# A change to a kernel

A Trainium2 kernel in raw Bass. Each change is traced through the code before it is run; then its result is given, and at the end why.

## The inputs

From the reference program:

~~~python
D_MODEL = 1024
BATCH = 1
SEQ = 256
DEPTH = 2
CHUNK = 64
Q_BLOCK = 128
PLE_DIM = 256
D_FF = 2816
CONV_DIM = 512
CONV_GROUPS = 8
CONV_K = 3
N_HEADS = 8
NOPE_DIM = 128
ROPE_DIM = 64
V_DIM = 128
Q_LORA = 384
KV_LORA = 256
ROPE_THETA = 10000.0
EPS = 1e-6
QK_DIM = NOPE_DIM + ROPE_DIM
ATTN_SCALE = QK_DIM ** -0.5
IN_SPLITS = (CONV_DIM, CONV_DIM, CONV_DIM, Q_LORA, KV_LORA, ROPE_DIM, D_MODEL, D_MODEL)
IN_COLS = sum(IN_SPLITS)
HEAD_DIM = 64
ATTN_WIDTH = D_MODEL // 2
ATTN_HEADS = ATTN_WIDTH // HEAD_DIM
KV_HEADS = 2
GROUP = ATTN_HEADS // KV_HEADS
IDX_HEADS = 16
IDX_DIM = 64
INDEX_TOPK = 256
CONV_WIDTH = D_MODEL // 4
CONV_KERNEL = 31
POOL_WIDTH = D_MODEL // 4
POOL_GROUPS = 4
POOL_GROUP_DIM = POOL_WIDTH // POOL_GROUPS
POOL_WINDOWS = (2, 4, 8, 16)
POOL_PAD = max(POOL_WINDOWS)
MIX_WIDTH = ATTN_WIDTH + CONV_WIDTH + POOL_WIDTH
D_FF_2 = 4 * D_MODEL
ROPE_THETA_2 = 500000.0
ROPE_DIM_2 = HEAD_DIM // 4
MAX_POS_OFFSET = 1024
NORM_EPS = 1e-6
LN_EPS = 1e-5
def setup_inputs(seed=0):
    out = dict(first_inputs(seed))
    for name, value in second_inputs(seed + 1).items():
        if name != "x":
            out[name + "_2"] = value
    return out
def setup_inputs(seed=0):
    import zlib
    import numpy as np
    out = dict(_drawn_inputs(seed))
    spreads = {}
    factors = {'q_norm': 3.255, 'kv_norm': 2.881, 'conv_ln_b_2': 4.396}
    for name, (base, spread) in spreads.items():
        noise = np.random.default_rng([zlib.crc32(name.encode()), seed]).standard_normal(out[name].shape)
        drawn = base * np.exp(spread * noise) if base else spread * noise
        out[name] = __import__('jax').numpy.asarray(drawn.astype(out[name].dtype))
    for name, factor in factors.items():
        out[name] = (out[name] * factor).astype(out[name].dtype)
    return out
~~~

## The kernel

This version passes the check below. Parts that the changes do not touch are left out, as marked.

~~~python
import math
from contextlib import ExitStack
import numpy as np
import concourse.bass as bass
from concourse import mybir
F32 = mybir.dt.float32
F32R = mybir.dt.float32r
I32 = mybir.dt.int32
ALU = mybir.AluOpType
ACT = mybir.ActivationFunctionType
AX_X = mybir.AxisListType.X
P = 128
T = 256
TB = T // P
D = 1024
KD = D // P
# ... lines 17 to 36 left out
HEADS = 8
PAIRS = HEADS // 2
# ... lines 39 to 119 left out
    return (CHUNK_AT[here] + c) % RING
def owner(here, c):
    at = CHUNK_AT[here] + c
    for block, layer in ALL:
        if CHUNK_AT[block, layer] <= at < CHUNK_AT[block, layer] + len(CHUNKS[block]):
            return (block, layer), at - CHUNK_AT[block, layer]
def chunk_shape(here, c):
    (block, _), c = owner(here, c)
    return CHUNKS[block][c]
F1, A1, B1, C1, E1 = 0, 33, 36, 42, 43
D1, GC1, E2 = (E1 + 3, E1 + 4, E1 + 6, E1 + 7), E1 + 5, E1 + 8
W1 = 66
F2 = W1 + 4
P1 = F2 + 32
G1 = F2 + 34
QK2, A2, G2_IN, KV2, P2, Q2, PW2, M2 = 0, 2, 3, 7, 8, 9, 14, 16
# ... lines 136 to 141 stand in the diff
def down_chunk(j):
    return M2 + (2 * j + 4 if j < MLP_STEPS - 3 else MLP_STEPS + j)
U1 = dict(f1=0, a=22, b=25, c=32, e=33, w=84, vec=88, p=89, f2=90, proj=112, gate=116)
UNITS1 = 120
def e_units():
    names = []
    for hp in range(PAIRS):
        names += [(name, hp) for name in ("qn", "qr", "k", "rot", "v")]
        names += [("pt0", hp - 1), ("pt1", hp - 1)] if hp else []
        names += [("gm", hp)]
        names += [("o", hp - 1)] if hp else [("d", 0), ("d", 1)]
        names += [("sc0", hp), ("sc1", hp)] + ([] if hp else [("gc", 1), ("d", 2), ("d", 3)])
    names += [("pt0", PAIRS - 1), ("pt1", PAIRS - 1), ("o", PAIRS - 1), ("gc", 2), ("gc", 3)]
    at = U1["e"] + len(names)
    out = {name: U1["e"] + i for i, name in enumerate(names)}
    out["gc", 0] = U1["c"]
    assert at == U1["w"]
    return out
UE = e_units()
def units_2():
    names = [("qk", 0), ("qk", 1), "a", "g", "kit", ("qit", 0)]
# ... lines 163 to 169 stand in the diff
    names += ["p"] + [("proj", i) for i in range(4)] + [("gate", i) for i in range(4)]
    return {n: i for i, n in enumerate(names)}
U2 = units_2()
UNITS2 = len(U2)
assert UNITS1 % WORK == 0 and UNITS2 % WORK == 0
class Signal:
    def __init__(self, sem, one, two, tokens=0, before=0, between=0):
        self.sem, self.tokens = sem, tokens
        self.names = {1: one if isinstance(one, list) else None, 2: two if isinstance(two, list) else None}
        self.per = {1: len(one) if isinstance(one, list) else one, 2: len(two) if isinstance(two, list) else two}
        self.base = {0: 0, 1: before, 15: before + DEPTH * self.per[1]}
        self.base[2] = self.base[15] + between
        self.base[3] = self.base[2] + DEPTH * self.per[2]
        self.made = {1: 0, 2: 0}
    def after(self, here, event):
        block, layer = here
# ... lines 186 to 189 left out
    def at(self, here, event):
        return self.sem, self.after(here, event)
    def event(self, here, name):
        names = self.names[here[0]]
        at = self.made[here[0]]
# ... lines 195 to 200 left out
        self.per = {1: one, 2: two}
# ... lines 202 to 204 left out
    def at(self, here, unit):
        block, layer = here
        return self.of(unit), (self.base[block] + layer * self.per.get(block, 0) + unit) // WORK + 2
def heads_of(name):
    return [(name, h) for h in range(HEADS)]
def build(nc, ins, out):
    with ExitStack() as ctx:
        def sb(name, shape, dt=F32):
            return ctx.enter_context(nc.sbuf_tensor(name, shape, dt))
        def semaphore(name):
            return ctx.enter_context(nc.semaphore(name))
# ... lines 216 to 232 left out
        ka = sb("ka", [P, 2, 3, T], F32R)
        kb = sb("kb", [P, 2, 3, T], F32R)
# ... lines 235 to 306 left out
        py = cut(fa, 5788, 2, T)
        taps = (cs[:, 0:2, :], cs[:, 2:4, :], av)
        sq_pre = cut(fa, 4156, KD, T)
        idx = fa[:, 6300:6684]
# ... lines 311 to 318 left out
        qih, qil = cut(ra, 2048, 2, 2, T), cut(ra, 3072, 2, 2, T)
        qh, ql = cut(ra, 4096, 4, T), cut(ra, 5120, 4, T)
# ... lines 321 to 328 left out
        acc = ctx.enter_context(nc.psum_tensor("acc", [P, NB, 512], F32))
        work = ctx.enter_context(nc.psum_tensor("work", [P, WORK, 512], F32))
        sums = acc[:, 0, :].rearrange("p (a t) -> p a t", a=2)
# ... lines 332 to 335 left out
        def bank(unit):
            return work[:, unit % WORK, :]
# ... lines 338 to 343 left out
        unit_ready = Signal(semaphore("unit_ready"), UNITS1, UNITS2, before=4)
# ... lines 345 to 349 left out
        dot_ready = Signal(semaphore("dot_ready"), 0, 12)
        relu_done = Signal(semaphore("relu_done"), 0, 12)
        dot_taken = Signal(semaphore("dot_taken"), 0, 12)
# ... lines 353 to 379 left out
        part_2 += [("pt", 0), "pool"] + [("pt", hd) for hd in range(1, 6)] + ["ota", ("pt", 6), ("pt", 7), "otb", "ly", "pw", "p"]
# ... lines 381 to 385 left out
        vec_out = Signal(semaphore("vec_out"),
# ... lines 387 to 392 left out
                         + [x for hd in range(HEADS) for x in [("rinv", hd)] + ([("max", hd + 2)] if hd + 2 < HEADS else [])
# ... lines 394 to 488 left out
        def norm_rows(engine, name, layer, at, n, lead=False, slot=0):
# ... lines 490 to 504 left out
        def _(sp):
            for half in range(2):
                at = slice(half * 512, half * 512 + 512)
                sp.dma_start(x_sb[:, :, at], ins["x"][0, :, at].rearrange("(b p) d -> p b d", p=P)).then_inc(x_full[half], 16)
            def load(block, layer, c):
# ... lines 510 to 513 left out
                if at >= RAWS:
                    sp.wait_ge(lo_done.sem, at - RAWS + 1)
                    sp.sem_inc(slots_free, 1)
                sp.dma_start(dst, src).then_inc(raw_full[at % RAWS], 16)
            def rows_2(layer):
                at = DEPTH + layer
                def rows(*args, **more):
                    norm_rows(sp, *args, **more)
                rows("norm_mix_pre_2", layer, V2_PRE, 8, slot=at)
                rows("norm_mix_post_2", layer, V2_MIXPOST, 8, slot=at)
                rows("norm_mlp_pre_2", layer, V2_MLPPRE, 8, slot=at)
                rows("norm_mlp_post_2", layer, V2_MLPPOST, 8, slot=at)
                rows("conv_dw_2", layer, V2_DW, 62, lead=True, slot=at)
                rows("conv_b_2", layer, V2_CB, 2, slot=at)
                rows("conv_ln_g_2", layer, V2_LG, 2, slot=at)
                rows("conv_ln_b_2", layer, V2_LB, 2, slot=at)
                rows("pool_scale_2", layer, V2_PS, 2, slot=at)
# ... lines 531 to 534 left out
            for layer in range(DEPTH):
                here = (1, layer)
                if layer:
                    sp.wait_ge(*unit_taken.at((1, layer - 1), U1["p"]))
                    sp.sem_inc(slots_free, 1)
# ... lines 540 to 544 left out
                else:
                    sp.wait_ge(vec_ready.sem, 3)
                    sp.sem_inc(slots_free, 1)
# ... lines 548 to 551 left out
            for layer in range(DEPTH):
# ... lines 553 to 555 left out
                sp.sem_inc(slots_free, 1)
# ... lines 557 to 560 left out
                sp.sem_inc(slots_free, 1)
# ... lines 562 to 565 left out
            for i, (tb, at, n) in enumerate(parts):
# ... lines 567 to 576 left out
        def _(gp):
            gp.memset(vrow[:, :, :], 0.0).then_inc(start_rows, 1)
            gp.memset(pw[:, :, :], 0.0)
            gp.memset(ka[:, :, :, :].bitcast(F32), 0.0)
            gp.memset(kb[:, :, :, :].bitcast(F32), 0.0)
            gp.memset(vp[:, :, :, :, :].bitcast(F32), 0.0)
            gp.memset(zero_r[:, :].bitcast(F32), 0.0).then_inc(zeroed, 1)
            for i, name in enumerate(("positions", "positions_2")):
                gp.dma_start(fa[:, 7176 + 256 * i:7432 + 256 * i].bitcast(I32),
                             ins[name].to_broadcast([P, T])).then_inc(start_full, 16)
            for layer in range(DEPTH):
# ... lines 588 to 600 left out
                gp.sem_inc(gp_turn, 1)
# ... lines 602 to 608 left out
                gp.sem_inc(gp_turn, 1)
# ... lines 610 to 613 left out
                for i, (dst, src) in enumerate(sums_of):
                    gp.wait_ge(pool_step.sem, pool_step.after(here, 2 * i))
                    by, rows = 2 ** i, slice(64 * (i % 2), 64 * (i % 2) + 64)
# ... lines 617 to 619 left out
                    gp.tensor_tensor(py[rows, i // 2, :], dst[rows, i // 2, POOL_PAD:], rcnt[rows, i // 2, :],
# ... lines 621 to 626 left out
        def _(act):
# ... lines 628 to 719 left out
            for layer in range(DEPTH):
# ... lines 721 to 754 left out
                act.activation(ka[0:64, 0, 0, :], kr1[0:64, :], ACT.Copy)
                act.activation(kb[64:128, 0, 0, :], kr1[0:64, :], ACT.Copy).then_inc(part_hi.event(here, "kr"), 1)
# ... lines 757 to 764 left out
                def probs_hi(hp):
                    for hd in range(2):
                        u = UE[f"pt{hd}", hp]
                        hi_of_unit(here, u, (f"pt{hd}", hp), pth[:, hd, :], bank(u)[:, 0:384])
                def output_hi(hp):
                    hi_of_unit(here, UE["o", hp], ("o", hp), oh, bank2(UE["o", hp]))
                for hp in range(PAIRS):
# ... lines 772 to 793 left out
                    for hd in range(2):
                        act.wait_ge(vec_out.sem, vec_out.after(here, ("max", 2 * hp + hd)))
                        for tb, (a, n) in enumerate(((0, P), (P, T))):
# ... lines 797 to 866 left out
            for layer in range(DEPTH):
# ... lines 868 to 877 left out
                def relus(c):
                    for i in range(3):
                        act.wait_ge(*dot_ready.at(here, 3 * c + i))
                        act.activation(acc[:, 1 + i, :], acc[:, 1 + i, :], ACT.Relu).then_inc(relu_done.sem, 1)
# ... lines 882 to 899 left out
                def pe_taps():
                    act.wait_ge(*pe_taps_done.at(here, 0))
                    act.wait_ge(*tap_added.at(here, LAST_TAP - 3))
                    act.activation(taps[(LAST_TAP - 1) % 3], acc[:, 3, :].rearrange("p (a t) -> p a t", a=2),
                                   ACT.Copy).then_inc(taps_made.sem, 1)
                def index_queries(c):
                    hi_of_unit(here, U2["qit", c], ("qit", c), qih[:, c % 2, :, :], bank2(U2["qit", c]))
# ... lines 907 to 921 left out
                act.activation(ka[0:64, 0, 2, :], bank(U2["kit"])[0:64, 0:T], ACT.Copy)
                act.activation(kb[64:128, 0, 2, :], bank(U2["kit"])[64:128, 0:T], ACT.Copy).then_inc(part_hi.event(here, "kit"), 1)
# ... lines 924 to 966 left out
                act.activation(ka[0:64, 0, 0:2, :], bank2(U2["kt"])[0:64, :, :], ACT.Copy)
                act.activation(kb[64:128, 0, 0:2, :], bank2(U2["kt"])[64:128, :, :], ACT.Copy).then_inc(part_hi.event(here, "kt"), 1)
                hi_of_unit(here, U2["qt", 0], ("qt", 0), qh[:, 0:2, :], bank2(U2["qt", 0]))
# ... lines 970 to 973 left out
                hi_of_unit(here, U2["qt", 1], ("qt", 1), qh[:, 2:4, :], bank2(U2["qt", 1]))
                def exps(hd):
                    act.wait_ge(*vec_out.at(here, ("max", hd)))
                    for tb, (a, n) in enumerate(((0, P), (P, T))):
# ... lines 978 to 991 left out
                for hd in range(HEADS):
                    if hd + 1 < HEADS:
                        exps(hd + 1)
                    u = U2["pt", hd]
                    hi_of_unit(here, u, ("pt", hd), pt2h[:, hd % 2, :], bank(u)[:, 0:384])
# ... lines 997 to 1023 left out
                output(HEADS - 1)
# ... lines 1025 to 1038 left out
                def squares_of_acc(first):
                    for b in range(NB):
                        act.wait_ge(*acc_done.at(here, first + b))
                        src = acc[:, b, :].rearrange("p (a t) -> p a t", a=2)
# ... lines 1043 to 1092 left out
                if layer == DEPTH - 1:
                    act.wait_ge(last_half, 1)
                    act.activation(gate[:, 3, 0, :], acc[:, 1, 0:T], ACT.Sigmoid).then_inc(last_half, 1)
# ... lines 1096 to 1104 left out
        def _(v):
            made = [0]
            def chain(here, *instructions):
                instructions[-1].then_inc(step, 1)
                made[0] += 1
                v.wait_ge(step, made[0])
# ... lines 1111 to 1147 left out
            def norm_lo(here, n, gain, banks=range(NB), x=None, rows=None):
                hi, lo = x or (xh, xl)
                for k in rows or range(2 * banks[0], 2 * banks[-1] + 2):
# ... lines 1151 to 1156 left out
            def fold(here, event):
                v.wait_ge(*sq_ready.at(here, event + NB - 1))
                chain(here, v.tensor_tensor(sq[:, 0:4, :], sq[:, 0:4, :], sq[:, 4:8, :], ALU.add))
                chain(here, v.tensor_tensor(sq[:, 0:2, :], sq[:, 0:2, :], sq[:, 2:4, :], ALU.add))
# ... lines 1161 to 1168 left out
            def ffn(here, f, u, name, use, following, x=None, third=None):
# ... lines 1170 to 1199 left out
                for b in range(NB):
                    v.wait_ge(acc_done.sem, acc_done.after(here, use * NB + b))
                    v.scalar_tensor_tensor(h[:, 2 * b:2 * b + 2, :], acc[:, b, :].rearrange("p (a t) -> p a t", a=2), 0.5,
# ... lines 1203 to 1211 left out
            def masked_scores(here, unit, slot, s, bias, scale, name, how=ALU.add):
# ... lines 1213 to 1216 left out
                for tb, (a, n) in enumerate(((0, P), (P, T))):
# ... lines 1218 to 1220 left out
            def normalised(here, slot, p, name):
                v.wait_ge(act_out.sem, act_out.after(here, ("exp", name)))
                chain(here, v.reciprocal(small[:, 20 + 2 * slot:22 + 2 * slot], small[:, 16 + 2 * slot:18 + 2 * slot]))
                for tb, (a, n) in enumerate(((0, P), (P, T))):
# ... lines 1225 to 1227 left out
            for i in range(WORK):
                v.sem_inc(unit_taken.of(i), 1)
            v.sem_inc(acc_taken.sem, NB)
            start = (0, 0)
            def rope_angles():
# ... lines 1233 to 1235 left out
                chain(start, v.tensor_copy(turns[:, 0, :], pos[:, 0:T]), v.tensor_copy(turns[:, 1, :], pos[:, T:2 * T]))
                for i in range(2):
                    last = v.tensor_scalar(cs[:, 2 * i, :], turns[:, i, :], consts[:, C_COL + i:C_COL + i + 1], None, ALU.mult)
                chain(start, last)
# ... lines 1240 to 1242 left out
                chain(start, v.tensor_scalar(turns, a0, 1.0 / TWO_PI, magic, ALU.mult, ALU.add))
                chain(start, v.tensor_scalar(turns, turns, magic, None, ALU.subtract))
                for part in TWO_PI_PARTS:
                    chain(start, v.scalar_tensor_tensor(a0, turns, -part, a0, ALU.mult, ALU.add))
                chain(start, v.tensor_scalar(a1, a0, PI_BELOW, -PI_BELOW, ALU.min, ALU.max))
                chain(start, v.tensor_scalar(a0, a0, TWO_PI / 4, None, ALU.add))
                chain(start, v.tensor_scalar(turns, a0, PI_BELOW, TWO_PI, ALU.is_gt, ALU.mult))
                chain(start, v.tensor_tensor(a0, a0, turns, ALU.subtract))
# ... lines 1251 to 1256 left out
            v.tensor_copy(vecs[:, 0, :], acc[:, 1, 0:P]).then_inc(vec_ready.sem, 1)
            cos1, sin1 = (cs[:, i, :] for i in range(2))
            for layer in range(DEPTH):
# ... lines 1260 to 1283 left out
                chain(here, v.memset(z[:, :, 0:2], 0.0))
# ... lines 1285 to 1292 left out
                chain(here, v.tensor_tensor(kr1, kr1, kr2, ALU.add))
# ... lines 1294 to 1307 left out
                v.tensor_tensor(ka[0:64, 1, 0, :], kr1[0:64, :], ka[0:64, 0, 0, :].bitcast(F32), ALU.subtract)
                v.tensor_tensor(kb[64:128, 1, 0, :], kr1[0:64, :], ka[0:64, 0, 0, :].bitcast(F32), ALU.subtract).then_inc(
                    part_lo.event(here, "kr"), 1)
                for i in range(2, 4):
# ... lines 1312 to 1314 left out
                    chain(here, v.tensor_tensor(z[:, t:t + 2, 2:2 + T], z[:, t:t + 2, 2:2 + T], cg[:, t:t + 2, :], ALU.mult))
                    next_lo(here, B1 + i)
                for j in range(3):
# ... lines 1318 to 1323 left out
                    chain(here, last)
# ... lines 1325 to 1332 left out
                def conv_gate(i):
                    v.wait_ge(act_out.sem, act_out.after(here, ("gconv", i)))
                    chain(here, v.tensor_tensor(merged[:, 2 * i:2 * i + 2, :], merged[:, 2 * i:2 * i + 2, :],
# ... lines 1336 to 1346 left out
                def probs_lo(hp):
                    for hd in range(2):
                        u = UE[f"pt{hd}", hp]
                        lo_of_unit(here, u, (f"pt{hd}", hp), ptl[:, hd, :], bank(u)[:, 0:384], pth[:, hd, :])
# ... lines 1351 to 1353 left out
                for hp in range(PAIRS):
# ... lines 1355 to 1389 left out
                    for hd in range(2):
                        masked_scores(here, UE[f"sc{hd}", hp], hd, s_sb, mask1, SCALE1, 2 * hp + hd)
# ... lines 1392 to 1413 left out
                for b in range(NB):
                    v.wait_ge(acc_done.sem, acc_done.after(here, NB + b))
                    v.tensor_tensor(mt[:, b, :, :], acc[:, b, :].rearrange("p (a t) -> p a t", a=2),
# ... lines 1417 to 1453 left out
                if layer == DEPTH - 1:
                    final = vecs[:, 1, V1_FINAL:V1_FINAL + KD]
                    v.memset(joint[:, 24:25], EPS * EPS)
                    chain(here, v.tensor_tensor(joint[:, 0:8], final, vecs[:, 2, V2_PRE:V2_PRE + KD], ALU.mult),
                          v.tensor_tensor(joint[:, 16:24], final, final, ALU.mult))
                    chain(here, v.tensor_scalar(joint[:, 16:24], joint[:, 16:24], EPS, None, ALU.add))
# ... lines 1460 to 1465 left out
                def gate_product(i):
                    v.wait_ge(act_out.sem, act_out.after(here, ("gate", i)))
                    chain(here, v.tensor_tensor(gate[:, i, :, :], gate[:, i, :, :], pp[:, 2 * i:2 * i + 2, :], ALU.mult))
# ... lines 1469 to 1500 left out
            for layer in range(DEPTH):
                here = (2, layer)
                def rope(view, heads, name):
                    n = (P, TB, heads, 16)
                    a, b = (x[:, 0:TB * heads * 16].rearrange("p (a b n) -> p a b n", a=TB, b=heads) for x in (rope_a, rope_b))
                    cos, sin = (rope_cs[:, i, :, :].rearrange("p (a o) n -> p a o n", o=1) for i in range(2))
                    v.tensor_tensor(a, view[:, :, :, 0:16], cos.to_broadcast(n), ALU.mult)
                    v.tensor_tensor(b[:, :, :, 0:8], view[:, :, :, 8:16], sin[:, :, :, 0:8].to_broadcast([P, TB, heads, 8]), ALU.mult)
                    chain(here, v.tensor_tensor(b[:, :, :, 8:16], view[:, :, :, 0:8],
                                                sin[:, :, :, 8:16].to_broadcast([P, TB, heads, 8]), ALU.mult))
                    v.tensor_tensor(view[:, :, :, 0:16], a, b, ALU.add).then_inc(vec_out.event(here, ("rope", name)), 1)
                def rope_unit(unit, name, heads=4):
                    ready(here, U2[unit])
                    rope(bank2(U2[unit])[:, :, 0:heads * 64].rearrange("p a (b n) -> p a b n", b=heads), heads, name)
                def index_queries(c):
                    u = U2["qit", c]
                    lo_of_unit(here, u, ("qit", c), qil[:, c % 2, :, :], bank2(u), qih[:, c % 2, :, :])
                def final_norm(banks):
                    for b in banks:
                        for k in (2 * b, 2 * b + 1):
                            last = v.scalar_tensor_tensor(h[:, k, :], h[:, k, :], column((1, 1), V1_FINAL + k),
# ... lines 1522 to 1539 stand in the diff
                        last = v.scalar_tensor_tensor(vp[:, 1, tb, :, 64:128],
                                                      bank2(U2["kv"])[:, tb, P:2 * P].rearrange("p (g n) -> p g n", g=2),
                                                      rstd_col[:, tb:tb + 1], vp[:, 0, tb, :, 64:128].bitcast(F32),
                                                      ALU.mult, ALU.subtract)
                    last.then_inc(unit_taken.of(U2["kv"]), 1)
                next_lo(here, QK2)
                v.wait_ge(*col_ready.at(here, 0))
                chain(here, v.reciprocal(rstd_col, std_col))
                for tb in range(TB):
                    ready(here, U2["qk", tb])
                    last = v.tensor_scalar(wi[:, tb, :], bank(U2["qk", tb])[:, 320:336], rstd_col[:, tb:tb + 1], IDX_SCALE,
                                           ALU.mult, ALU.mult)
                chain(here, last)
                rope(work[:, U2["qk", 0] % WORK:U2["qk", 0] % WORK + 2, 0:320].rearrange("p a (b n) -> p a b n", b=5), 5, "qk")
                if layer == 0:
                    v.wait_ge(std_ready.sem, std_ready.after(mid, 0))
                    v.reciprocal(rstd[:, 0, :], std[:, 0, :]).then_inc(rstd_ready.sem, 1)
# ... lines 1557 to 1569 left out
                v.tensor_tensor(ka[0:64, 1, 2, :], kit[0:64, 0:T], ka[0:64, 0, 2, :].bitcast(F32), ALU.subtract)
                v.tensor_tensor(kb[64:128, 1, 2, :], kit[64:128, 0:T], kb[64:128, 0, 2, :].bitcast(F32), ALU.subtract).then_inc(
# ... lines 1572 to 1585 left out
                chain(here, v.tensor_tensor(work_a, idx, causal, ALU.add))
                def keys_lo():
                    v.wait_ge(part_hi.sem, part_hi.after(here, "kt"))
                    kt = bank2(U2["kt"])
                    v.tensor_tensor(ka[0:64, 1, 0:2, :], kt[0:64, :, :], ka[0:64, 0, 0:2, :].bitcast(F32), ALU.subtract)
                    v.tensor_tensor(kb[64:128, 1, 0:2, :], kt[64:128, :, :], kb[64:128, 0, 0:2, :].bitcast(F32), ALU.subtract).then_inc(
                        unit_taken.of(U2["kt"]), 1)
                def queries_lo(i):
                    u = U2["qt", i]
                    lo_of_unit(here, u, ("qt", i), ql[:, 2 * i:2 * i + 2, :], bank2(u), qh[:, 2 * i:2 * i + 2, :])
                src, dst = work_a, work_b
                for r in range(TOPK // 8):
                    spans = [(slice(P * tb, P * tb + P * (tb + 1)), small[:, 64 + 8 * tb:72 + 8 * tb]) for tb in range(TB)]
                    for span, top in spans:
                        last = v.max(top, src[:, span])
                    chain(here, last)
# ... lines 1602 to 1614 left out
                    chain(here, v.memset(small[:, 26:27], 0.0))
                    src, dst = dst, src
                chain(here, v.scalar_tensor_tensor(idx, work_a, PICKED, causal, ALU.subtract, ALU.subtract))
# ... lines 1618 to 1627 left out
                for hd in range(2):
                    masked_scores(here, U2["sc", hd], hd % 2, s2_sb, idx, SCALE2, hd, ALU.subtract)
                queries_lo(1)
                lo_part(here, "pooly", pyl, py, pyh)
                for hd in range(HEADS):
                    rinv(hd)
                    u = U2["pt", hd]
                    if hd + 2 < HEADS:
                        masked_scores(here, U2["sc", hd + 2], hd % 2, s2_sb, idx, SCALE2, hd + 2, ALU.subtract)
                    lo_of_unit(here, u, ("pt", hd), pt2l[:, hd % 2, :], bank(u)[:, 0:384], pt2h[:, hd % 2, :])
# ... lines 1638 to 1655 left out
                    if hd == 6:
# ... lines 1657 to 1660 left out
                        v.sem_inc(unit_taken.of(U2["mean"]), 1)
# ... lines 1662 to 1676 left out
                def copy_of_acc(squares, b):
                    v.wait_ge(*sq_ready.at(here, squares + b))
                    v.tensor_copy(ob[:, 2 * b:2 * b + 2, :], acc[:, b, :].rearrange("p (a t) -> p a t", a=2)).then_inc(
                        acc_taken.sem, 1)
                def fold_of_three(squares):
                    for b in range(1, NB - 1):
                        v.wait_ge(*sq_ready.at(here, squares + b))
                        chain(here, v.tensor_tensor(sq[:, 0:2, :], sq[:, 0:2, :], sq[:, 2 * b:2 * b + 2, :], ALU.add))
                    v.tensor_tensor(sq[:, 0, :], sq[:, 0, :], sq[:, 1, :], ALU.add).then_inc(post_folded.sem, 1)
                def post_norm(name, squares, gain, following, x=None):
# ... lines 1687 to 1702 left out
                    chain(here, scaled_row(0))
                    v.tensor_tensor(h[:, 0, :], h[:, 0, :], ob[:, 0, :], ALU.add).then_inc(first_row.sem, 1)
                    scaled_bank_done(scaled_row(1))
                    norm_lo(here, *following, rows=(0,), x=x)
                    wait_scaled()
                    v.tensor_tensor(h[:, 1, :], h[:, 1, :], ob[:, 1, :], ALU.add).then_inc(h_new.sem, 1)
                    for b in range(1, NB):
# ... lines 1710 to 1715 left out
                        norm_lo(here, *following, rows=(1,) if b == 1 else (2 * b - 2, 2 * b - 1), x=x)
# ... lines 1717 to 1719 left out
                    if name == "mixpost":
                        v.sem_inc(unit_taken.of(U2["mix"]), 1)
# ... lines 1722 to 1766 left out
                def gated_half(a, ready_at):
                    v.wait_ge(*ready_at)
                    chain(here, v.tensor_tensor(gate[:, 3, a, :], gate[:, 3, a, :], pp2[:, 6 + a, :], ALU.mult))
                    return v.tensor_tensor(h[:, 6 + a, :], h[:, 6 + a, :], gate[:, 3, a, :], ALU.add)
                for i in range(2, 4):
# ... lines 1772 to 1777 left out
                    if layer == DEPTH - 1 and i == 2:
                        for tb in range(TB):
                            v.wait_ge(out_ready, tb + 1)
                            v.tensor_copy(out_sb[:, tb, 0:512], acc[:, 2 * tb, :]).then_inc(out_rows, 1)
                        v.wait_ge(out_ready, 3)
                        v.tensor_copy(out_sb[:, :, 512:768], acc[:, 3, :].rearrange("p (a t) -> p a t", a=2)).then_inc(out_rows, 1)
                next_lo(here, G2 + 4)
                if layer < DEPTH - 1:
                    fold((2, 1), 0)
            v.wait_ge(out_ready, 4)
            v.tensor_copy(out_sb[:, 0, 768:1024], acc[:, 1, 0:T]).then_inc(out_rows, 1)
        @block_ctx.tensor
        def _(pe):
            def free(here, unit):
                pe.wait_ge(*unit_taken.at(here, unit - WORK))
            def weights(here, c):
                pe.wait_ge(lo_done.sem, lo_done.after(here, c))
                return w_hi[:, ring(here, c), :], w_lo[:, ring(here, c), :]
            def product(dst, pairs, start=True, stop=True, group=True):
                for i, ((ah, al), (bh, bl)) in enumerate(pairs):
                    pe.matmul(dst, ah, bh, start=start and i == 0, stop=False, skip_group_check=not group)
# ... lines 1799 to 1804 stand in the diff
                    pe.matmul(dst, zero_r[:, :], rot_r[:, :, :].rearrange("p a b -> p (a b)"), start=True, stop=True,
                              skip_group_check=True)
            def tiles(pair, *index):
                return pair[0][index], pair[1][index]
            def columns(w, at, n=P):
                return w[0][:, at:at + n], w[1][:, at:at + n]
            everything = slice(None)
            def project(here, c, unit, depth=KD, cols=256, x=None, first=0, n=2):
                x = x or (xh, xl)
                free(here, unit)
                w = weights(here, c)
                for m in range(n):
                    last = product(bank2(unit)[:, m, :], [(columns(w, k * cols + (first + m) * P), tiles(x, everything, k, everything))
                                                          for k in range(depth)])
                last.then_inc(unit_ready.sem, 1)
            def halves(here, c, unit, between, x=None):
                x = x or (xh, xl)
                free(here, unit)
# ... lines 1823 to 1828 left out
                for m in range(2):
# ... lines 1830 to 1833 left out
                    last = product(bank2(unit)[:, m, :], [(columns(w, k * 256 + m * P), tiles(x, everything, k, everything))
                                                          for k in range(KD)])
                last.then_inc(unit_ready.sem, 1)
            def pair(here, c, units, wait, name=None, norm=None, n=(2, 2), x=None, idle=0):
                x = x or (xh, xl)
                for u in units:
                    free(here, u)
                w = [weights(here, c + i) for i in range(len(units))]
                warm(bank2(units[0])[:, 0, :], idle)
                for k in range(KD):
                    wait(k)
                    for i, u in enumerate(units):
                        for m in range(n[i]):
                            last = product(bank2(u)[:, m, :], [(columns(w[i], k * 256 + m * P), tiles(x, everything, k, everything))],
# ... lines 1848 to 1852 left out
            def pair_by_halves(here, c, units, wait, name, norm):
                w = [None, None]
                def rows_of_unit(i, ks):
                    if w[i] is None:
                        free(here, units[i])
                        w[i] = weights(here, c + i)
                    for k in ks:
                        wait(k)
                        for m in range(2):
                            last = product(bank2(units[i])[:, m, :],
# ... lines 1863 to 1872 left out
                halves(here, c + 2, units[1] + 1, lambda: summed(here, name, norm))
# ... lines 1874 to 1897 left out
            def accumulate(here, c, x, done=None, first=False, banks=range(NB), half=None):
                if half is not None:
                    pe.wait_ge(wide_half, half)
# ... lines 1901 to 1903 left out
                for b in banks:
                    for a in range(2):
                        last = product(acc[:, b, a * T:a * T + T],
# ... lines 1907 to 1914 left out
            def ffn(here, f, u, n, name, use, before_last=None):
                last = f + (33 if before_last is not None else 32)
                e = 0 if use == 0 else FF_STEPS
                if (f, here) == (F1, (1, 0)):
                    free(here, u)
                    for _ in range(16):
                        pe.matmul(bank2(u)[:, 0, 0:P], zero_r[:, :], zero_r[:, :], start=True, stop=True, skip_group_check=True)
                    pe.wait_ge(first_lo, 1)
                    w = w_hi[:, 0, :], w_lo[:, 0, :]
                    for k in range(KD):
# ... lines 1925 to 1927 left out
                        for m in range(2):
                            done = product(bank2(u)[:, m, :], [(columns(w, k * 256 + m * P), tiles((xh, xl), everything, k, everything))],
# ... lines 1930 to 1954 left out
            for b in range(NB):
                pe.wait_ge(x_full[b // 2], 16)
                free(start, b)
# ... lines 1958 to 1962 left out
            flip(acc[:, 1, 0:P], vrow[:, 0, :]).then_inc(vec_ready.sem, 1)
            pe.wait_ge(zeroed, 1)
            for layer in range(DEPTH):
# ... lines 1966 to 1972 left out
                free(here, unit)
# ... lines 1974 to 1984 left out
                def probs(hp):
                    for hd in range(2):
                        u = UE[f"pt{hd}", hp]
                        free(here, u)
# ... lines 1989 to 1992 left out
                def output(hp):
                    u = UE["o", hp]
                    free(here, u)
                    for hd in range(2):
                        pe.wait_ge(*unit_taken.at(here, UE[f"pt{hd}", hp]))
                        values = [(vh[:, hp % 2, kt, hd * P:hd * P + P], vl[:, hp % 2, kt, hd * P:hd * P + P]) for kt in range(TB)]
                        product(bank2(u)[:, hd, :], [(values[0], (pth[:, hd, 0:T], ptl[:, hd, 0:T]))], stop=False)
                        last = product(bank2(u)[:, hd, P:T], [(values[1], (pth[:, hd, T:384], ptl[:, hd, T:384]))], start=False)
# ... lines 2001 to 2004 left out
                for hp in range(PAIRS):
# ... lines 2006 to 2008 left out
                    free(here, u)
                    w = weights(here, c + 1)
                    for hd in range(2):
                        last = product(bank2(u)[:, hd, :],
# ... lines 2013 to 2016 left out
                    free(here, u)
# ... lines 2018 to 2020 left out
                    free(here, u)
                    for tb in range(TB):
                        last = product(
                            bank2(u)[:, tb, :],
                            [(tiles(latent, everything, 3 + k, slice(tb * P, tb * P + P)),
# ... lines 2026 to 2042 left out
                    for hd in range(2):
                        u = UE[f"sc{hd}", hp]
                        free(here, u)
                        kr = (ka, kb)[hd]
                        for tb, at in ((0, 0), (1, P)):
                            n, queries = P * (tb + 1), slice(tb * P, tb * P + P)
                            last = product(bank(u)[:, at:at + n],
                                           [((qnh[:, hd, queries], qnl[:, hd, queries]), (knh[:, hd, 0:n], knl[:, hd, 0:n])),
                                            ((qrh[:, queries], qrl[:, queries]), (kr[:, 0, 0, 0:n], kr[:, 1, 0, 0:n]))])
# ... lines 2052 to 2073 left out
                free(here, U1["vec"])
# ... lines 2075 to 2084 left out
                free(here, U1["p"])
# ... lines 2086 to 2098 left out
            for layer in range(DEPTH):
                here = (2, layer)
                for tb in range(TB):
                    free(here, U2["qk", tb])
                w = [weights(here, QK2)]
                for k in range(KD):
# ... lines 2105 to 2107 left out
                    for tb in range(TB):
                        last = product(bank(U2["qk", tb])[:, 0:336], [(tiles((xh, xl), everything, k, slice(tb * P, tb * P + P)),
# ... lines 2110 to 2113 left out
                halves(here, A2, U2["a"], lambda: summed(here, "pre" if layer else "scale", 0, by_token=True))
                def token_half(c, unit, tb, w):
                    return product(bank2(U2[unit])[:, tb, :], [(tiles((xh, xl), everything, k, slice(tb * P, tb * P + P)),
                                                                columns(w, k * 256, 256)) for k in range(KD)])
                def by_token(c, unit, between=None):
                    free(here, U2[unit])
                    w = weights(here, c)
                    for tb in range(TB):
                        if tb and between is not None:
                            between()
                        last = token_half(c, unit, tb, w)
                    last.then_inc(unit_ready.sem, 1)
                def turned(unit, src, n=2):
                    free(here, U2[unit])
                    for t in range(n):
                        for tb in range(TB):
                            last = flip(bank2(U2[unit])[:, t, tb * P:tb * P + P], src[:, tb, t * P:t * P + P])
# ... lines 2131 to 2147 stand in the diff
                turned(("qit", 0), tm[:, 0, :, :])
                for c in range(1, 4):
                    by_token(QI2[c], ("qi", c))
                    if c == 1:
                        pe.wait_ge(*unit_taken.at(here, U2["kit"]))
                    dots(c - 1)
                    pe.wait_ge(*unit_taken.at(here, U2["qi", c]))
                    turned(("qit", c), tm[:, c % 2, :, :])
                by_token(KV2, "kv")
                dots(3)
                if layer == 0:
                    summed_by_bank(here, 0, sums[:, 0, :], sum_ready.event(here, "pre"), sq_pre)
                project(here, P2, U2["pool"])
                by_token(Q2, ("q", 0))
                pe.wait_ge(*part_hi.at(here, "kd"))
                turned("kt", kd)
                def first_queries():
                    pe.wait_ge(*unit_taken.at(here, U2["q", 0]))
                    turned(("qt", 0), tm[:, 0, :, :])
                by_token(Q2 + 1, ("q", 1), first_queries)
                parts_left = [(j, k) for j in PE_TAPS for k in range(2)]
                def some_parts(n):
                    for j, k in [parts_left.pop(0) for _ in range(n)]:
                        last = pe.matmul(acc[:, 3, k * T:k * T + T], diags[2 * (j - LAST_TAP) + k], yp[:, k, j:j + T],
                                         start=(j, k) == (LAST_TAP, 0), stop=j == CONV_K2 - 1, skip_group_check=True)
                    if not parts_left:
                        last.then_inc(pe_taps_done.sem, 1)
                pe.wait_ge(*dot_taken.at(here, 11))
                pe.wait_ge(*diag_made.at(here, 0))
# ... lines 2177 to 2191 stand in the diff
                    pe.wait_ge(*act_out.at(here, ("exp", hd)))
                    for a in range(3):
                        last = flip(bank(u)[:, a * P:a * P + P], p2_sb[:, hd % 2, a * P:a * P + P])
                    last.then_inc(unit_ready.sem, 1)
                def output(hd):
                    u = U2["out", hd]
                    free(here, u)
                    pe.wait_ge(*unit_taken.at(here, U2["pt", hd]))
                    slot, g = hd % 2, hd // 4
                    values = [(vp[:, 0, kt, g, 64:128], vp[:, 1, kt, g, 64:128]) for kt in range(TB)]
                    product(bank(u)[:, 0:64], [((pt2h[:, slot, 0:P], pt2l[:, slot, 0:P]), values[0])])
                    last = product(bank(u)[:, 64:128], [((pt2h[:, slot, P:T], pt2l[:, slot, P:T]), values[0]),
                                                        ((pt2h[:, slot, T:384], pt2l[:, slot, T:384]), values[1])])
                    last.then_inc(unit_ready.sem, 1)
                def sum_of(unit, src):
                    free(here, U2[unit])
                    for k in range(2):
                        last = pe.matmul(bank(U2[unit])[:, 0:T], ones, src[:, k, :], start=k == 0, stop=k == 1)
                    last.then_inc(unit_ready.sem, 1)
                pe.wait_ge(*unit_taken.at(here, U2["kt"]))
                pe.wait_ge(*unit_taken.at(here, U2["kv"]))
                pe.wait_ge(*unit_taken.at(here, U2["qt", 0]))
                def rows(at):
# ... lines 2215 to 2228 stand in the diff
                    if hd:
                        output(hd - 1)
                    if 1 < hd < 6:
                        if hd == 2:
                            pe.wait_ge(*dot_taken.at(here, 11))
                            for k in range(2):
                                pe.wait_ge(*unit_taken.at(here, U2["poolw", k]))
                        if hd == 5:
                            pe.wait_ge(*taps_made.at(here, len(SENT_TAPS) - 1))
                        accumulate(here, WO2_POOL, rows(6), first=True, banks=(hd - 2,), half=2 * layer + 1 if hd < 4 else None)
                    if hd == 0:
                        pe.wait_ge(*part_lo.at(here, "poolw"))
                        pe.wait_ge(*part_lo.at(here, "pooly"))
                        for k in range(2):
                            u = U2["poolw", k]
                            free(here, u)
                            product(bank(u)[:, 0:T], [((pwh[:, k, :], pwl[:, k, :]), (pyh[:, k, :], pyl[:, k, :]))]).then_inc(
# ... lines 2246 to 2252 left out
                    if hd > 5:
                        pe.wait_ge(*unit_taken.at(here, U2["ota"]))
                        accumulate(here, WO2_LOW, rows(0), banks=(hd - 6,), half=2 * layer + 2)
                pe.wait_ge(*sq_ready.at(here, NB))
                sum_of("var", ln_s)
                output(HEADS - 1)
                accumulate(here, WO2_LOW, rows(0), banks=(2,))
                pe.wait_ge(*unit_taken.at(here, U2["out", HEADS - 1]))
                turned("otb", ot[1])
                accumulate(here, WO2_LOW, rows(0), banks=(3,))
                pe.wait_ge(*unit_taken.at(here, U2["otb"]))
                accumulate(here, WO2_HIGH, rows(2), banks=range(2))
                pe.wait_ge(*part_lo.at(here, "ly"))
                project(here, PW2, U2["pw"], depth=2, x=(lyh, lyl))
                accumulate(here, WO2_HIGH, rows(2), banks=range(2, NB))
                pe.wait_ge(*unit_taken.at(here, U2["pw"]))
                free(here, U2["mix"])
                def sum_by_token(dst, event, norm):
                    pe.wait_ge(*sq_ready.at(here, event + NB - 1))
                    for k in (KD - 2, KD - 1, 0):
                        if k == 0:
                            pe.wait_ge(*post_folded.at(here, norm))
                        for tb in range(TB):
                            last = pe.matmul(dst[:, tb:tb + 1], sq[:, k, tb * P:tb * P + P], ones[:, 0:1],
                                             start=k == KD - 2 and tb == 0, stop=k == 0, skip_group_check=True)
# ... lines 2278 to 2283 left out
                accumulate(here, WO2_CONV, rows(4), done=0)
                free(here, U2["up", 0])
# ... lines 2286 to 2299 left out
                free(here, u)
# ... lines 2301 to 2327 left out
            for tb in range(TB):
                token_rows(acc[:, 2 * tb, :], tb, 0, 4).then_inc(out_ready, 1)
            def third_quarter():
                pe.wait_ge(h_new.sem, h_new.after(end, -2))
                for tb in range(TB):
                    last = token_rows(acc[:, 3, tb * T:tb * T + T], tb, 4, 2)
                last.then_inc(out_ready, 1)
            w = weights(here, G2 + 4)
            rows = [tiles((gh, gl), everything, k, everything) for k in range(KD)]
            product(acc[:, 1, 0:T], [(columns(w, k * 256), rows[k]) for k in range(KD)]).then_inc(last_half, 1)
            third_quarter()
            free(here, U2["gate", 3])
            product(bank(U2["gate", 3])[:, 0:T], [(columns(w, k * 256 + P), rows[k]) for k in range(KD)]).then_inc(
# ... lines 2341 to 2343 left out
            flip(acc[:, 1, 0:P], h[:, 6, 0:P])
            flip(bank(U2["gate", 0])[:, 0:P], h[:, 6, P:T])
            pe.wait_ge(h_new.sem, h_new.after(end, -1))
            flip(acc[:, 1, P:T], h[:, 7, 0:P]).then_inc(out_ready, 1)
            flip(bank(U2["gate", 0])[:, P:T], h[:, 7, P:T]).then_inc(out_ready, 1)
def constants():
    c = np.zeros((P, C_WIDTH), np.float32)
    c[:, C_ID:C_ID + P] = np.eye(P)
    for at, width, half in ((C_R1, 64, 32), (C_R2, 64, 8)):
        for p in range(P):
            if p % width < half:
                c[p + half, at + p] = -1.0
            elif p % width < 2 * half:
                c[p - half, at + p] = 1.0
# ... lines 2358 to 2394 left out
~~~

## The check

Each version is built for the chip and then run in the instruction-level simulator with its race detector on. The run must end, and the outputs must be finite and agree with the reference within bounds. A version can fail by a data race, a semaphore race, a deadlock, NaN or inf, wrong values, a read of memory that it has not written, or a refusal by the build. The simulator fills memory that was never written with NaN and refuses most reads of bytes that still belong to an earlier tile. The race detector takes semaphore waits and drains, with what follows from them, as order. Queue order serves between TensorE's matmuls and transposes, except in the row-tile case below; on another engine it does not order a compute instruction's write after an earlier compute instruction's read, whatever the distance. It also counts as data races, when nothing orders them, two engines on one PSUM bank and 32-partition quadrant, reads included; two matmuls from different row tiles of one tiling mode into one bank and quadrant; and two Pool instructions in which different Q7 cores both read or both write the same 16 partitions, the cores being counted from each operand's start partition. A wait on an engine's compute instruction covers its earlier compute instructions. Most reads of SBUF or PSUM bytes last written under another tensor's name are refused, padding included.

## Change 1, to the kernel above

~~~diff
--- before.py
+++ after.py
@@ -136,6 +136,8 @@
 QI2 = (None, 4, 5, 6)
 WO2_POOL, WO2_LOW, WO2_HIGH, WO2_CONV = 11, 12, 13, 15
 INDEX_HEADS = (12, 0, 4, 8)
+DOTS_LATE = ((1, 0), (2, 0), (2, 256), (3, 0))
+DOTS_EARLY = ((1, 256), (3, 256), (1, 384), (3, 384))
 G2 = M2 + 32
 def up_chunk(j):
     return M2 + (2 * j - 3 if j >= 3 else j)
@@ -163,7 +165,7 @@
     names += [("qi", 1), ("qit", 1), ("qi", 2), ("qit", 2), ("qi", 3), ("qit", 3), "kv", "pool"]
     names += [("q", 0), "kt", ("qt", 0), ("q", 1), ("sc", 0), ("sc", 1), ("qt", 1)]
     for hd in range(HEADS):
-        names += [("pt", hd)] + ([("sc", hd + 2)] if hd + 2 < HEADS else []) + ([("out", hd - 1)] if hd else [])
+        names += [("pt", hd)] + ([("sc", hd + 2), ("sc", hd + 3)] if hd % 2 == 0 and hd + 2 < HEADS else []) + ([("out", hd - 1)] if hd else [])
         names += {0: [("poolw", 0), ("poolw", 1)], 5: ["ota"], 6: ["mean"]}.get(hd, [])
     names += ["var", ("out", HEADS - 1), "otb", "pw", "mix"]
     names += [("up", j) for j in range(MLP_STEPS)]
@@ -1522,18 +1524,17 @@
                                                           rstd[:, 1, :], ALU.mult, ALU.mult)
                         last.then_inc(h_new.sem, 1)
                 def weighted(c):
-                    for i in range(3):
-                        v.wait_ge(*relu_done.at(here, 3 * c + i))
-                        n, dst, tb = (T, idx[:, P:384], 1) if i < 2 else (P, idx[:, 0:P], 0)
-                        for g in range(512 // n):
-                            hd = INDEX_HEADS[c] + (2 * i if i < 2 else 0) + g
-                            src = acc[:, 1 + i, g * n:g * n + n]
-                            if c == 0 and g == 0 and i != 1:
+                    v.wait_ge(*relu_done.at(here, 3 * c + 2))
+                    for g in range(4):
+                        hd = INDEX_HEADS[c] + g
+                        for n, dst, tb, (b, x) in ((T, idx[:, P:384], 1, DOTS_LATE[g]), (P, idx[:, 0:P], 0, DOTS_EARLY[g])):
+                            src = acc[:, b, x:x + n]
+                            if c == 0 and g == 0:
                                 last = v.tensor_scalar(dst, src, wi[:, tb, hd:hd + 1], None, ALU.mult)
                             else:
                                 last = v.scalar_tensor_tensor(dst, src, wi[:, tb, hd:hd + 1], dst, ALU.mult, ALU.add)
-                            chain(here, last)
-                        v.sem_inc(dot_taken.sem, 1)
+                        chain(here, last)
+                    v.sem_inc(dot_taken.sem, 3)
                 def values_lo():
                     v.wait_ge(part_hi.sem, part_hi.after(here, "kd"))
                     for tb in range(TB):
@@ -1799,6 +1800,13 @@
                     pe.matmul(dst, ah, bl, start=False, stop=False, skip_group_check=not group)
                     last = pe.matmul(dst, al, bh, start=False, stop=stop and i == len(pairs) - 1,
                                      skip_group_check=not group)
+                return last
+            def side_by_side(dsts, queries, keys):
+                for i, (a, b) in enumerate(((0, 0), (0, 1), (1, 0))):
+                    for half in range(2):
+                        rows = slice(64 * half, 64 * half + 64)
+                        last = pe.matmul(dsts[half], queries[a][rows], keys[half][b][rows], start=i == 0, stop=i == 2,
+                                         tile_position=(64 * half, 0), skip_group_check=True)
                 return last
             def warm(dst, n):
                 for _ in range(n):
@@ -2131,17 +2139,14 @@
                     last.then_inc(unit_ready.sem, 1)
                 def dots(c):
                     pe.wait_ge(*unit_taken.at(here, U2["qit", c]))
-                    for i in range(3):
-                        if c:
-                            pe.wait_ge(*dot_taken.at(here, 3 * (c - 1) + i))
-                        n, queries, heads = (T, slice(P, T), 2) if i < 2 else (P, slice(0, P), 4)
-                        for g in range(heads):
-                            tile = i if i < 2 else g // 2
-                            keys = (ka, kb)[g % 2]
-                            last = product(acc[:, 1 + i, g * n:g * n + n],
-                                           [((qih[:, c % 2, tile, queries], qil[:, c % 2, tile, queries]),
-                                             (keys[:, 0, 2, 0:n], keys[:, 1, 2, 0:n]))])
-                        last.then_inc(dot_ready.sem, 1)
+                    if c:
+                        pe.wait_ge(*dot_taken.at(here, 3 * c - 1))
+                    for n, queries, at in ((T, slice(P, T), DOTS_LATE), (P, slice(0, P), DOTS_EARLY)):
+                        for tile in range(2):
+                            last = side_by_side([acc[:, b, x:x + n] for b, x in at[2 * tile:2 * tile + 2]],
+                                                (qih[:, c % 2, tile, queries], qil[:, c % 2, tile, queries]),
+                                                [(keys[:, 0, 2, 0:n], keys[:, 1, 2, 0:n]) for keys in (ka, kb)])
+                    last.then_inc(dot_ready.sem, 3)
                 project(here, G2_IN, U2["g"])
                 pe.wait_ge(*unit_taken.at(here, U2["qk", 1]))
                 turned("kit", kd, 1)
@@ -2177,15 +2182,15 @@
                 pe.wait_ge(*vec_out.at(here, "glu"))
                 some_parts(3)
                 def scores(hd):
-                    u = U2["sc", hd]
-                    free(here, u)
-                    keys = (ka, kb)[hd % 2]
+                    units = [U2["sc", hd + half] for half in range(2)]
+                    for u in units:
+                        free(here, u)
                     for tb, at in ((0, 0), (1, P)):
                         n, queries = P * (tb + 1), slice(tb * P, tb * P + P)
-                        last = product(bank(u)[:, at:at + n],
-                                       [((qh[:, hd // 2, queries], ql[:, hd // 2, queries]),
-                                         (keys[:, 0, hd // 4, 0:n], keys[:, 1, hd // 4, 0:n]))])
-                    last.then_inc(unit_ready.sem, 1)
+                        last = side_by_side([bank(u)[:, at:at + n] for u in units],
+                                            (qh[:, hd // 2, queries], ql[:, hd // 2, queries]),
+                                            [(keys[:, 0, hd // 4, 0:n], keys[:, 1, hd // 4, 0:n]) for keys in (ka, kb)])
+                    last.then_inc(unit_ready.sem, 2)
                 def probs(hd):
                     u = U2["pt", hd]
                     free(here, u)
@@ -2215,14 +2220,13 @@
                     return xh[:, at:at + 2, :], xl[:, at:at + 2, :]
                 some_parts(1)
                 scores(0)
-                scores(1)
                 pe.wait_ge(*unit_taken.at(here, U2["q", 1]))
                 turned(("qt", 1), tm[:, 1, :, :])
                 for hd in range(HEADS):
                     if hd < 2:
                         some_parts(3 - 2 * hd)
                     probs(hd)
-                    if hd + 2 < HEADS:
+                    if hd % 2 == 0 and hd + 2 < HEADS:
                         if hd == 2:
                             pe.wait_ge(*unit_taken.at(here, U2["qt", 1]))
                         scores(hd + 2)
~~~

### Trace

1. The diff, hunk by hunk.
 - New tuples `DOTS_LATE` and `DOTS_EARLY`: (acc bank, column) for each of four index heads.
 - `units_2`: the `sc` units come in pairs at even `hd`; this touches the unit numbers and `work` banks.
 - `weighted` (vector): one wait on `relu_done`, event 3c+2; a loop over four heads; one `dot_taken` increment of 3.
 - `side_by_side` (tensor): matmuls over partitions 0-63 and 64-127, `tile_position` (0,0) and (64,0).
 - `dots`: one `dot_taken` wait, acc banks 1-3 through `side_by_side`, `dot_ready` +3.
 - `scores`: two units per call, `unit_ready` +2.
 - The head loop: `scores(1)` goes, and `scores(hd + 2)` runs only at even `hd`.

2. Columns of the new layout. Late heads (n=256): bank 1 [0:256], bank 2 [0:256], bank 2 [256:512], bank 3 [0:256]. Early heads (n=128): bank 1 [256:384] and [384:512], bank 3 [256:384] and [384:512]. The ranges are disjoint, and all three banks are full, so `relus` reads only written columns of `acc[:, 1 + i, :]`.

3. Unit numbering. For hd = 0..5 the old list gave one `sc` each; the new one gives two at hd = 0, 2, 4, six again, so `UNITS2` is unchanged. With sc0 at 0: sc1 1, qt1 2, pt0 3, sc2 4, sc3 5, poolw 6 and 7, pt1 8, out0 9, pt2 10, sc4 11, sc5 12, out1 13, pt3 14, out2 15, pt4 16, sc6 17, sc7 18. Tensor issue order: `scores(0)`, qt1, pt0, `scores(2)`, poolw, pt1, out0, pt2, `scores(4)`, out1. It matches, so a +2 at the end of each pair keeps the running count equal to the unit number.

4. Can the early second score unit deadlock? Taking `WORK` as 4 (eight banks less the four of acc), sc3 needs sc1 taken, sc5 needs pt1 (8) taken, sc7 needs pt3 (14) taken. Vector at hd=1 runs `masked_scores(... hd + 2)` for head 3, whose unit 5 is already issued, then `lo_of_unit` for pt1. The scalar engine's `exps(2)` needs max 2, made by vector at hd=0. At hd=3 vector uses sc5, issued at tensor's hd=2. No cycle appears in the printed lines.

5. Query readiness. `scores(2)` uses `qh[:, 1, ...]`, filled by qt0; `scores(4)` uses index 2 and comes after the retained wait on `("qt", 1)` at hd=2. `scores(6)` at hd=4 follows it. `scores(0)` follows the qt0 wait. This closes.

6. Does cutting to 64 rows lose a term? `ka` holds keys in partitions 0-63 and zeros elsewhere from the memset; `kb` holds them in 64-127. `keys[half][b][rows]` takes `ka` at 0-63 and `kb` at 64-127, with the query of the same partitions. The omitted products were zeros. The operand starts 0 and 64 agree with the tile positions (the Trainium skill's TensorE page asks for that match). The three terms hh, hl, lh are kept.

7. `weighted`. At c=0 the wait is for relu event 2, so all three banks are rectified. For g=0 late goes to `idx[:, P:384]` from bank 1, early to `idx[:, 0:P]`; both are `tensor_scalar` when c == 0. For g=1..3 they accumulate. The two destinations of one g are disjoint, and `chain` increments on the second and waits, which covers the first. Head numbers: tile = g // 2, half = g % 2 on both sides, matching `at[2 * tile:2 * tile + 2]`. The `dot_taken` +3 comes after the last chain; totals 3, 6, 9, 12 meet the tensor waits on events 2, 5, 8 and the later wait on 11.

8. `dot_ready` +3 on the last matmul. Does it cover the other row tile? The TensorE page says matmuls start and end in program order, and the check lets a wait on an engine's instruction cover its earlier ones. The scalar engine's three waits per chunk are then met at once. A completion increment of 2 or 3 on an engine instruction is not something the printed lines did before; the Bass rules speak of increments of 1 for compute, and `v.sem_inc` already takes `NB`. Nothing printed shows a refusal, so it remains a small risk.

9. Are two row tiles put in one bank in `scores`? Half 0 goes to the bank of unit sc(hd), half 1 to that of sc(hd+1), adjacent units, so different banks. Both column blocks (0 and 128) keep the same half on the same bank. No crossing inside a call.

10. The same question for `dots`. Early pass: tile 0 takes heads 0 and 1, banks 1 and 3; tile 1 takes heads 2 and 3, banks 1 and 3. Half 0 is always bank 1 and half 1 bank 3. Late pass, run by hand:
 - tile 0: i=0, half 0 to bank 1 [0:256]; half 1 (rows 64-127) to bank 2 [0:256]; the same for i=1 and i=2. The last matmul is half 1, bank 2.
 - tile 1: i=0, half 0 (rows 0-63) to bank 2 [256:512]; half 1 to bank 3 [0:256].
 So `DOTS_LATE[1]` puts row tile 64 in bank 2 and `DOTS_LATE[2]` puts row tile 0 in it. Both outputs span all 128 partitions, hence the same quadrants.

11. Is anything between them? The loop `for tile in range(2)` goes straight from one `side_by_side` to the next, with no wait and no increment; the only waits are before both, and the only increment after everything. The last half-1 matmul of tile 0 and the first half-0 matmul of tile 1 are neighbours in the queue. The PSUM page says different row tiles cannot access one bank at the same time, that software must synchronise them, and that measured cases raised errors or gave wrong sums even on different columns. Queue order does not serve across row tiles under this check, so disjoint columns do not help. Banks 1 and 3 keep one row tile each within a chunk.

12. Weighing. The bank 2 crossing occurs in the first `dots(0)` of the first layer of block 2 and in every later chunk, on every schedule, since no wait separates the pair. Numbering, sums, readiness and semaphore counts hold. The larger completion increments are a lesser doubt about the build. The forecast is a PSUM data race between two row tiles in acc bank 2.

Verdict before the run: it fails with a data race (chance of passing: 4 in 100).

### Result

The version failed with a data race.

~~~text
PsumBankConflict: PSUM bank conflict (core 0): PE WRITE(acc) and the earlier PE WRITE(acc) both use PSUM bank 2, partitions 0-31, and nothing orders them: the earlier instruction is PE instruction #10445 and engine PE is only synchronized with PE instructions through #10391. PSUM collision: two Tensor Engine matmuls from different row tiles (stationary operands at SBUF partitions 64 and 0, tiling mode 64x128) write the same PSUM bank quadrant (partitions 0-127 and 0-127) without ordering. The PE array runs different row tiles of one tiling mode concurrently; on trn2 this is NRT error 1004 (PSUM_COLLISION) at 4 or more fp32 columns per matmul and silently wrong sums at 1-2 columns.
Prior Instruction I-18050 :  PE Matmult out=[dt.float32@acc_set+1024:[[2048, 128], [1, 256]]] in=[dt.float32r@kb_set+98816:[[1536, 64], [1, 256]], dt.float32r@ra_set+658820:[[10244, 64], [1, 128]]] start_tensor_calc=False stop_tensor_calc=True tile_size=(64, 128) tile_position=(64, 0) 
Current Instruction I-18051 :  PE Matmult out=[dt.float32@acc_set+1280:[[2048, 128], [1, 256]]] in=[dt.float32r@ka_set+512:[[1536, 64], [1, 256]], dt.float32r@ra_set+2436:[[10244, 64], [1, 128]]] start_tensor_calc=True stop_tensor_calc=False tile_size=(64, 128) tile_position=(0, 0) 
~~~

## Trying a fix

Step 10 found it: I-18050 (`kb`, tile 64) ends late tile 0 in bank 2 columns 0-255, `acc_set+1024`; I-18051 (`ka`, tile 0) begins late tile 1 at `acc_set+1280`. Each half needs 768 columns, so one of three banks stays shared; the crossing needs a completion wait.

~~~diff
--- before.py
+++ after.py
@@ -2142,10 +2142,13 @@
                     if c:
                         pe.wait_ge(*dot_taken.at(here, 3 * c - 1))
-                    for n, queries, at in ((T, slice(P, T), DOTS_LATE), (P, slice(0, P), DOTS_EARLY)):
+                    for n, queries, at in ((P, slice(0, P), DOTS_EARLY), (T, slice(P, T), DOTS_LATE)):
                         for tile in range(2):
+                            if n == T and tile == 1:
+                                last.then_inc(dot_ready.sem, 1)
+                                pe.wait_ge(*dot_ready.at(here, 3 * c))
                             last = side_by_side([acc[:, b, x:x + n] for b, x in at[2 * tile:2 * tile + 2]],
                                                 (qih[:, c % 2, tile, queries], qil[:, c % 2, tile, queries]),
                                                 [(keys[:, 0, 2, 0:n], keys[:, 1, 2, 0:n]) for keys in (ka, kb)])
-                    last.then_inc(dot_ready.sem, 3)
+                    last.then_inc(dot_ready.sem, 2)
                 project(here, G2_IN, U2["g"])
                 pe.wait_ge(*unit_taken.at(here, U2["qk", 1]))
~~~

The tensor wait on event 3c covers late tile 0 before late tile 1 enters bank 2. With the early pass first, bank 1 is complete at that increment, so its `Relu` meets only writes to banks 2 and 3. The total stays 1 + 2 = 3 per chunk. Bank reuse by the next chunk follows `dot_taken`. The paired `scores` and their reordered units had not been reached by the failing run, so a hidden second fault is the main risk. Chance of passing: 82 in 100.

The patched version passed the check.

The pass confirms that the patched `dots`, with `pe.wait_ge(*dot_ready.at(here, 3 * c))` before late tile 1, meets the check; the patched version was not run on a chip. The patch cures the fault. It gives up the overlap of the two late tiles where they meet. The pass order, the split increments and the paired `scores` passed together, so none is proven alone. Inside one call `scores` needed no such wait, as its halves use different banks there. The body of `Signal.after` is left out, so the count that event `3 * c` stands for is inferred from the other uses of `dot_ready`; the pass agrees with that reading.

## Why change 1 failed

The deciding rule, in the check, the message and the PSUM page, is that TensorE writes from different row tiles of one tiling mode need ordering to share a bank and quadrant.

Before the change, `dots` used full-row matmuls through `product`, so queue order was enough within a bank.

A chip would be harmed too: the PSUM page measured error 1004 for such writes at 4 or more fp32 columns per matmul, and the late ones have 256.

The trace in hindsight. The forecast before the first run was right. Steps 10 and 11 decided it.

One phrase goes further than its source. Step 11 credits the PSUM page with row-tile errors "even on different columns"; the page's disjoint-column cases pair two different engines, and its row-tile sentence gives only bank × quadrant. The message itself shows disjoint columns.

The unit numbers, column ranges and semaphore totals recount correctly. Step 4 rested on a guess, "Taking `WORK` as 4", since that line is left out; the patched version's run showed no deadlock with the paired units. Step 8's doubt about increments of 2 or 3 is settled for 2: the patched version keeps `last.then_inc(unit_ready.sem, 2)` and has `last.then_inc(dot_ready.sem, 2)`. The failing version reached the simulator with its 3 as well, so the build did not refuse it.

To carry over. When full-row matmuls are split into row tiles at partitions 0 and 64, list the PSUM bank of every output per row tile, across successive calls too. Disjoint columns and queue order do not separate two row tiles of one tiling mode in one bank and quadrant.
